# A change to a kernel

A Trainium2 kernel in Tile. Each change is traced through the code before it is run; then its result is given, and at the end why.

## The inputs

From the reference program:

~~~python
D_MODEL = 1024
BATCH = 1
SEQ = 1024
DEPTH = 2
DEC_BATCH = 1
DEC_SEQ = 32
PAST_LEN = 256
CHUNK = 64
N_A = DEPTH // 2
N_B = DEPTH - N_A
POOL_WINDOWS = (2, 4, 8, 16)
POOL_GROUP = D_MODEL // 8
POOL_WIDTH = 4 * POOL_GROUP
POOL_HIST = max(POOL_WINDOWS) - 1
N_DIFF_HEADS = 4
DIFF_HEAD_DIM = D_MODEL // 16
DIFF_V_DIM = 2 * DIFF_HEAD_DIM
DIFF_Q_WIDTH = N_DIFF_HEADS * 2 * DIFF_HEAD_DIM
DIFF_OUT_WIDTH = N_DIFF_HEADS * DIFF_V_DIM
N_MEM = 256
N_MEM_HEADS = 4
MEM_HEAD_DIM = D_MODEL // 8
MEM_WIDTH = N_MEM_HEADS * MEM_HEAD_DIM
MIX_IN = POOL_WIDTH + MEM_WIDTH
MIX_OUT = POOL_WIDTH + MEM_WIDTH
D_FF = 4 * D_MODEL
Q_BLOCK = 128
EPS = 1e-6
kernel_name = "yoco_pool_diffattn_streaming_step"
_drawn_inputs = setup_inputs
def setup_inputs(seed: int = 0) -> dict:
    key = jax.random.key(seed)
    ks = iter(jax.random.split(key, 32))
    f32 = jnp.float32
    nrm = lambda shape, s=1.0: jax.random.normal(next(ks), shape, f32) * s
    gain = lambda shape: 1.0 + 0.05 * jax.random.normal(next(ks), shape, f32)
    return {
        "x_prompt": nrm((BATCH, SEQ, D_MODEL)),
        "x_sample": nrm((DEC_BATCH, DEC_SEQ, D_MODEL)),
        "mem_prompt": nrm((BATCH, N_MEM, D_MODEL)),
        "cache_k": nrm((DEC_BATCH, PAST_LEN, N_DIFF_HEADS, DIFF_V_DIM)),
        "cache_v": nrm((DEC_BATCH, PAST_LEN, N_DIFF_HEADS, DIFF_V_DIM)),
        "cache_mem_k": nrm((DEPTH, DEC_BATCH, N_MEM, N_MEM_HEADS, MEM_HEAD_DIM)),
        "cache_mem_v": nrm((DEPTH, DEC_BATCH, N_MEM, N_MEM_HEADS, MEM_HEAD_DIM)),
        "state_pool": nrm((N_A, DEC_BATCH, POOL_HIST, POOL_WIDTH)),
        "g_attn": gain((DEPTH, D_MODEL)),
        "w_in": nrm((DEPTH, D_MODEL, MIX_IN), D_MODEL ** -0.5),
        "w_out": nrm((DEPTH, MIX_OUT, D_MODEL), MIX_OUT ** -0.5),
        "g_mem": gain((DEPTH, D_MODEL)),
        "w_mem_kv": nrm((DEPTH, D_MODEL, 2 * MEM_WIDTH), D_MODEL ** -0.5),
        "g_ffn": gain((DEPTH, D_MODEL)),
        "w_ff1": nrm((DEPTH, D_MODEL, D_FF), D_MODEL ** -0.5),
        "w_ff2": nrm((DEPTH, D_FF, D_MODEL), D_FF ** -0.5),
        "w_pool": nrm((N_A, 4, POOL_GROUP, POOL_GROUP), POOL_GROUP ** -0.5),
        "pool_scale": gain((N_A, POOL_WIDTH)),
        "lambda_qk": nrm((N_B, 4, DIFF_HEAD_DIM), 0.1),
        "g_subln": gain((N_B, DIFF_V_DIM)),
        "g_kv": gain((D_MODEL,)),
        "w_kv": nrm((D_MODEL, 2 * N_DIFF_HEADS * DIFF_V_DIM), D_MODEL ** -0.5),
        "g_final": gain((D_MODEL,)),
    }
def setup_inputs(seed=0):
    import zlib
    import numpy as np
    out = dict(_drawn_inputs(seed))
    spreads = {}
    factors = {'g_subln': 4.257}
    for name, (base, spread) in spreads.items():
        noise = np.random.default_rng([zlib.crc32(name.encode()), seed]).standard_normal(out[name].shape)
        drawn = base * np.exp(spread * noise) if base else spread * noise
        out[name] = __import__('jax').numpy.asarray(drawn.astype(out[name].dtype))
    for name, factor in factors.items():
        out[name] = (out[name] * factor).astype(out[name].dtype)
    return out
~~~

## The kernel

This version passes the check below. Parts that the changes do not touch are left out, as marked.

~~~python
import math
from contextlib import ExitStack
import numpy as np
import concourse.bass as bass
import concourse.tile as tile
from concourse import mybir
F32 = mybir.dt.float32
F32R = mybir.dt.float32r
AF = mybir.ActivationFunctionType
ALU = mybir.AluOpType
AX = mybir.AxisListType
D = 1024
SEQ = 1024
NS = 32
NT = SEQ + NS
GW = 352
# ... lines 17 to 22 left out
SC_MEM = 128.0 ** -0.5
SC_DIFF = 64.0 ** -0.5
NB = 16
YOFF = 896
GA, GM, GF, GKV, GFIN, PSC, GSUB = 0, 16, 32, 48, 56, 64, 68
class Kern:
    def __init__(self, ctx, tc, t):
        self.ctx, self.tc, self.nc, self.t = ctx, tc, tc.nc, t
    def mm3(self, ps, ah, al, bh, bl, first, last):
        mm = self.nc.tensor.matmul
        mm(ps, lhsT=ah, rhs=bh, start=first, stop=False)
        mm(ps, lhsT=ah, rhs=bl, start=False, stop=False)
        mm(ps, lhsT=al, rhs=bh, start=False, stop=last)
# ... lines 36 to 57 stand in the diff
    def g_dense(self, ps, W, g):
        hi, lo = W
        for c in range(C):
            self.mm3(ps, hi[:, c, :], lo[:, c, :], self.xh[g][:, c, :], self.xl[g][:, c, :],
                     c == 0, c == C - 1)
            yield 0.45
    def stile(self):
        return self.sctile()[:, :512]
    def mmtile(self):
        return self.psum.tile([128, 512], F32, tag="mm", name="mm", bufs=2)
    def dntile(self):
        return self.psum.tile([128, 512], F32, tag="dn", name="dn", bufs=2)
    def sctile(self):
        return self.psum.tile([128, 1024], F32, tag="sc", name="sc", bufs=2)
    def alloc_x(self, g):
        h = self.xpool.tile([128, C, GW], F32R, tag=f"xh{g}", name=f"xh{g}")
        l = self.xpool.tile([128, C, GW], F32R, tag=f"xl{g}", name=f"xl{g}")
        self.xh[g], self.xl[g] = h, l
# ... lines 76 to 83 left out
    def rstd(self, acc, n, pool, r, tile=None, tags=(("rs_a", 1), ("rs_y", 1))):
        nc = self.nc
        N = r.shape[-1]
        ps = (tile or self.stile)()[:, :N]
        nc.tensor.matmul(ps, lhsT=self.ones, rhs=acc, start=True, stop=True)
        a, y = [pool.tile([128, N], F32, tag=tag, name=tag, bufs=bufs) for tag, bufs in tags]
        eps = self.epsc
        nc.scalar.activation(y, ps, AF.Ln, bias=eps, scale=1.0 / n)
        nc.scalar.activation(a, ps, AF.Identity, bias=eps, scale=1.0 / n)
        nc.scalar.activation(y, y, AF.Exp, scale=-0.5)
        nc.scalar.activation(r, y, AF.Square)
        nc.vector.scalar_tensor_tensor(r, a, -0.5, r, ALU.mult, ALU.mult)
        nc.vector.scalar_tensor_tensor(r, r, 1.5, y, ALU.add, ALU.mult)
# ... lines 97 to 107 stand in the diff
        nc.scalar.preload_act_table_set("natural_log_exp_and_others")
        self.wpool = ctx.enter_context(tc.tile_pool(name="wpool", bufs=1))
        self.xpool = ctx.enter_context(tc.tile_pool(name="xpool", bufs=1))
        self.xh, self.xl, self.rs = [None] * NG, [None] * NG, [None] * NG
        b = self.base
        self.gains = b.tile([128, 69], F32, name="gains")
        nc.sync.dma_start(self.gains, t["gains"])
        self.ones = b.tile([128, 128], F32, name="ones")
        nc.vector.memset(self.ones, 1.0)
        self.epsc = b.tile([128, 1], F32, name="epsc")
        nc.vector.memset(self.epsc, EPS)
        self.kscr = [[self.dram.tile([128, 256], F32, name=f"kscr{l}{h}") for h in range(4)] for l in range(2)]
        self.vscr = [[self.dram.tile([128, 2, 128], F32, name=f"vscr{l}{h}") for h in range(4)] for l in range(2)]
        self.oscr = [[self.dram.tile([128, NT], F32, name=f"oscr{l}{c}") for c in range(8)] for l in range(2)]
        self.xscr = [self.dram.tile([128, C, GW], F32, name=f"xscr{g}") for g in range(NG)]
    def setup_late(self):
# ... lines 124 to 128 left out
        for i in range(0, 1152, 1024):
            n = min(1024, 1152 - i)
            dt = self.wpool.tile([128, 1024], F32, tag="wraw", name="dt", bufs=2)
            nc.sync.dma_start(dt[:, :n], t["dtab"][:, i:i + n])
            nc.gpsimd.tensor_copy(self.dtab[:, i:i + n], dt[:, :n])
        for h in range(4):
            nc.gpsimd.tensor_scalar(self.slid[:, h, :], self.ident, 8.0 * SLOPES[h], 1.0, ALU.mult, ALU.mult)
        lq = self.wpool.tile([128, 512], F32, tag="wraw", name="lq", bufs=2)
# ... lines 137 to 139 left out
        nc.vector.tensor_tensor(pr, lv[:, :, 0, :], lv[:, :, 1, :], ALU.mult)
# ... lines 141 to 145 left out
        nc.vector.tensor_scalar(self.lam, ex[:, 0:1], ex[:, 1:2], LAM_INIT, ALU.subtract, ALU.add)
        self.gsub = b.tile([128, 1], F32, name="gsub")
        nc.vector.tensor_scalar(self.gsub, self.gains[:, GSUB:GSUB + 1], 1.0 - LAM_INIT, None, ALU.mult)
# ... lines 149 to 153 left out
        acc = p.tile([128, 256], F32, tag="mks", name="macc", bufs=2)
        for c in range(C):
            self.sumsq_add(acc, self.mx[:, c, :], c == 0, p, 256, "mvs")
        self.rstd(acc, D, p, self.mr, None, (("mvs", 2), ("mvs", 2)))
    def mem_gain(self, l, p):
        nc = self.nc
        self.mh = p.tile([128, C, 256], F32R, tag="mh", name="mh")
        self.ml = p.tile([128, C, 256], F32R, tag="ml", name="ml")
        for c in range(C):
            k = GM + 8 * l + c
            g = self.gains[:, k:k + 1]
            nc.scalar.mul(self.mh[:, c, :], self.mx[:, c, :], g)
            nc.vector.scalar_tensor_tensor(self.ml[:, c, :], self.mx[:, c, :], g, self.mh[:, c, :].bitcast(F32),
# ... lines 167 to 173 stand in the diff
            yield 0.33
        s = p.tile([128, 256], F32, tag="mks", name="mks", bufs=2)
        nc.vector.tensor_tensor(s, ps, self.mr, ALU.mult)
        if j < 4:
            nc.sync.dma_start(t["mem_k"][l, j], s)
            nc.sync.dma_start(self.kscr[l][j], s)
            return
        yield 0.0
        pt = self.dntile()[:, :256]
        for a in range(2):
            nc.tensor.transpose(pt[:, 128 * a:128 * a + 128], s[:, 128 * a:128 * a + 128], self.ident)
        s2 = p.tile([128, 2, 128], F32, tag="mvs", name="mvs", bufs=2)
        nc.scalar.copy(s2.rearrange("p a b -> p (a b)"), pt)
        nc.sync.dma_start(t["mem_v"][l, j - 4], s2)
# ... lines 188 to 194 stand in the diff
        for g in range(NG):
            ps = self.dntile()[:, :GW]
            yield from self.g_dense(ps, W, g)
            qf = p.tile([128, GW], F32, tag="qf", name="qf", bufs=2)
            nc.vector.tensor_tensor(qf, ps, self.rs[g], ALU.mult)
            for a, lo, hi in ((0, 0, 512), (1, 512, SEQ)):
                lo, hi = max(lo, g * GW), min(hi, (g + 1) * GW)
                if lo < hi:
                    s = slice(lo - 512 * a, hi - 512 * a)
                    self.split(q[a][:, 0, s], q[a][:, 1, s], qf[:, lo - g * GW:hi - g * GW], nc.gpsimd)
            if g == NG - 1:
                nc.gpsimd.tensor_copy(qs[:, h, :], qf[:, GW - NS:])
        out[h] = q
    def mem_load_kv(self, l, h, p):
# ... lines 209 to 213 left out
        self.split(k[:, 0], k[:, 1], kr)
        vr = p.tile([128, 2, 128], F32, tag="mkr", name="mvr", bufs=1)
        nc.sync.dma_start(vr, self.vscr[l][h])
        self.split(v[:, 0], v[:, 1], vr)
        return k, v
    def mem_scores(self, p, kv, q, key):
        nc = self.nc
        k = kv[0]
        sc = self.sctile()
# ... lines 223 to 228 left out
        for i in range(4):
            v4 = pr[:, 256 * i:256 * i + 256]
            nc.gpsimd.tensor_scalar(v4, v4, rs[:, i:i + 1], 1.0, ALU.mult, ALU.mult)
# ... lines 232 to 234 left out
    def mem_values(self, l, h, half, p, kv, pr):
# ... lines 236 to 238 left out
        for a in range(2):
# ... lines 240 to 245 left out
            self.split(ph, pl, pt)
            parts.append((ph, pl))
# ... lines 248 to 255 left out
    def mem_sample(self, l, p, qs):
        nc, t = self.nc, self.t
        if l:
            kv = p.tile([128, 2, 4, 256], F32, tag="v", name="kvm", bufs=1)
            kc, vc = kv[:, 0], kv[:, 1].rearrange("p h (a e) -> p h a e", a=2)
        else:
            kc = self.qp.tile([128, 4, 256], F32, tag="q", name="mkc", bufs=self.nq)
            vc = self.qp.tile([128, 4, 2, 128], F32, tag="q", name="mvc", bufs=self.nq)
        nc.scalar.dma_start(kc, t["cmk"][l])
        nc.scalar.dma_start(vc, t["cmv"][l])
        yield from self.wait(3)
        sc = self.stile()
        for h in range(4):
            nc.tensor.matmul(sc[NS * h:NS * h + NS, :256], lhsT=qs[:, h, :], rhs=kc[:, h, :], start=True, stop=True)
        pr, rs = self.softmax(p, sc, 128, 1, 256, SC_MEM)
        nc.gpsimd.tensor_scalar(pr, pr, rs[:, 0:1], 1.0, ALU.mult, ALU.mult)
        yield from self.wait(4)
        pt = self.mmtile()[:, :256]
        for a in range(2):
            nc.tensor.transpose(pt[:, 128 * a:128 * a + 128], pr[:, 128 * a:128 * a + 128], self.ident)
        aT = p.tile([128, 256], F32, tag="aTh", name="msT", bufs=2)
        nc.scalar.copy(aT, pt)
        yield from self.wait(2)
        po = self.mmtile()[:, :128]
        for h in range(4):
            for a in range(2):
                b = 128 * a + NS * h
                nc.tensor.matmul(po[:, NS * h:NS * h + NS], lhsT=vc[:, h, a, :], rhs=aT[:, b:b + NS],
                                 start=a == 0, stop=a == 1)
        o = p.tile([128, 4, NS], F32, tag="os", name="oss", bufs=2)
        nc.scalar.copy(o.rearrange("p a b -> p (a b)"), po)
        for h in range(4):
            nc.sync.dma_start(self.oscr[l][4 + h][:, SEQ:], o[:, h, :])
# ... lines 289 to 296 stand in the diff
                yield from self.backlog(1)
                yield from self.mem_scores(p, kv, qq[h][half], ("m", l, h, half))
                self.later(2, self.mem_values(l, h, half, p, kv, self.mem_pr))
    def until(self, key):
        while key not in self.done:
            yield None
    def wait(self, w):
        while w > 0:
            yield 1.0
            w -= 1.0
    def drive(self, units, fill, ratio):
        self.queue, self.side, self.round = [], [], 0
        for unit in units:
            while self.step(unit, fill, ratio):
                pass
        idle = iter(())
        while self.queue or self.side:
            self.step(idle, fill, ratio)
    def step(self, unit, fill, ratio):
        w = next(unit, None)
        alive = w is not None
        owed = w or 0.0
        while self.queue and self.queue[0][0] <= self.round:
            t = next(self.queue[0][1], None)
            if t is None:
                self.queue.pop(0)
                continue
            owed += t
            break
        for x in list(self.side):
            t = next(x, None)
            if t is None:
# ... lines 329 to 333 left out
        while owed > 0:
            t = next(fill, -1.0)
            if t is None or t < 0:
                break
            owed -= t
        return alive
    def backlog(self, n):
        while len(self.queue) > n:
            yield 0.3
    def later(self, rounds, gen):
        self.queue.append((self.round + rounds, gen))
    def need(self, fill, where, k):
        while k not in where:
            t = next(fill, 0.0)
            assert t is not None or k in where
    def softmax(self, p, sc, P, n, W, scale, tag="pA3"):
        nc = self.nc
        st = p.tile([128, 16], F32, tag="st", name="st", bufs=4)
        pr = p.tile([128, n * W], F32, tag=tag, name="pr", bufs=2)
        nc.vector.tensor_reduce(st[:P, 0:n], sc[:P, :n * W].rearrange("p (a b) -> p a b", a=n), AX.X, ALU.max)
        nc.vector.tensor_scalar(st[:P, 4:4 + n], st[:P, 0:n], -scale, None, ALU.mult)
        for i in range(n):
            s = slice(W * i, W * i + W)
            nc.scalar.activation(pr[:P, s], sc[:P, s], AF.Exp, bias=st[:P, 4 + i:5 + i], scale=scale,
                                 accum_out=st[:P, 8 + i:9 + i])
        nc.vector.reciprocal(st[:P, 12:12 + n], st[:P, 8:8 + n])
        return pr, st[:, 12:16]
    def pool_tile(self, g):
        nc, t = self.nc, self.t
        U = self.qp.tile([128, 30 + SEQ + NS], F32, tag="q", name="U", bufs=self.nq)
        nc.gpsimd.memset(U[:, 0:15], 0.0)
        nc.sync.dma_start(U[:, 15 + SEQ:30 + SEQ], t["hist"][g])
        return U
    def pool_dense(self, W, U, gg, tile=None):
        nc = self.nc
        ps = (tile or self.dntile)()[:, :GW]
        yield from self.g_dense(ps, W, gg)
        n = min(GW, SEQ - gg * GW)
# ... lines 372 to 383 stand in the diff
        E = 30 + SEQ + NS
        nc.sync.dma_start(t["pool_p"][g], U[:, SEQ:SEQ + 15])
        nc.sync.dma_start(t["pool_s"][g], U[:, SEQ + 15 + NS:])
        src = U
        for k in range(g + 1):
            lo, sh = (2 << k) - 1, 1 << k
            dst = self.qp.tile([128, E], F32, tag="q", name="S", bufs=self.nq)
            (nc.gpsimd if g else nc.vector).tensor_tensor(dst[:, lo:], src[:, lo:], src[:, lo - sh:E - sh], ALU.add)
            src = dst
        df = src
        e = p.tile([128, 16], F32, tag="edge", name="edge", bufs=1)
        nc.vector.tensor_tensor(e[:, :w], src[:, 15:15 + w], self.icnt[:, :w], ALU.mult)
        nc.vector.scalar_tensor_tensor(df[:, 15:15 + SEQ], src[:, 15:15 + SEQ], 1.0 / w, U[:, 15:15 + SEQ],
                                       ALU.mult, ALU.subtract)
        nc.vector.scalar_tensor_tensor(df[:, 30 + SEQ:], src[:, 30 + SEQ:], 1.0 / w, U[:, 30 + SEQ:],
                                       ALU.mult, ALU.subtract)
        nc.vector.tensor_tensor(df[:, 15:14 + w], e[:, :w - 1], U[:, 15:14 + w], ALU.subtract)
        dh = self.qp.tile([128, NT], F32R, tag="q", name="dh", bufs=self.nq)
        dl = self.qp.tile([128, NT], F32R, tag="q", name="dl", bufs=self.nq)
        self.split(dh[:, :SEQ], dl[:, :SEQ], df[:, 15:15 + SEQ])
        self.split(dh[:, SEQ:], dl[:, SEQ:], df[:, 30 + SEQ:])
        out[g] = (dh, dl)
    def pool_out(self, g, p, d):
        dh, dl = d
        nc = self.nc
        sc = self.gains[:, PSC + g:PSC + g + 1]
        for gg in range(NG):
            s = slice(gg * GW, (gg + 1) * GW)
            ps = self.mmtile()[:, :GW]
            self.mm3(ps, self.wph[:, g, :], self.wpl[:, g, :], dh[:, s], dl[:, s], True, True)
            o = p.tile([128, GW], F32, tag="os", name="po", bufs=2)
# ... lines 415 to 421 stand in the diff
            self.claim(p, (("qf", GW, 2), ("st", 16, 4), ("pA3", 1024, 2), ("aTh", 512, 2), ("aTl", 512, 2),
# ... lines 423 to 428 stand in the diff
                        pass
            wr = p.tile([128, 4, 128], F32, tag="pA3", name="wpr", bufs=2)
            self.wph = p.tile([128, 4, 128], F32R, name="wph")
            self.wpl = p.tile([128, 4, 128], F32R, name="wpl")
            nc.sync.dma_start(wr, t["w_pool"])
            self.split(self.wph, self.wpl, wr)
# ... lines 435 to 481 stand in the diff
        for g in range(NG):
            ps = self.dntile()[:, :GW]
# ... lines 484 to 490 stand in the diff
            yield from self.g_dense(ps, W, g)
            qf = p.tile([128, GW], F32, tag="qf", name="qf", bufs=2)
            nc.vector.tensor_tensor(qf, ps, self.rs[g], ALU.mult)
            lo, end = g * GW, min((g + 1) * GW, SEQ)
            if h:
                yield from self.until(("s", h - 1, (end - 1) // 256))
            while lo < end:
                n = lo // 256
                hi = min(end, 256 * (n + 1))
                s = slice(lo - 256 * n, hi - 256 * n)
                if len(Q) == n:
                    Q.append(self.qp.tile([128, 2, 2, 256], F32R, tag="q", name="Q", bufs=self.nq))
                q = Q[n]
                for c in range(2):
                    b = slice(64 * c, 64 * c + 64)
                    self.split(q[b, c, 0, s], q[b, c, 1, s], qf[b, lo - g * GW:hi - g * GW], nc.gpsimd)
                lo = hi
                if hi == 256 * (n + 1):
# ... lines 509 to 515 left out
    def diff_keys(self, h, d, p, smp):
# ... lines 517 to 520 left out
        for a in range(4):
# ... lines 522 to 524 left out
            nc.vector.tensor_tensor(KS[64:128, 0, s], kst[0:64, s], KSf[0:64, 0, s], ALU.subtract)
            nc.vector.tensor_tensor(KS[0:64, 1, s], kst[64:128, s], KSf[64:128, 1, s], ALU.subtract)
        d["KS"] = KS
        nc.gpsimd.tensor_copy(smp["k"][:, h, :], kst[:, SEQ:])
    def diff_vals(self, h, d, p, smp):
# ... lines 530 to 533 left out
        for b in range(2):
# ... lines 535 to 538 left out
            self.split(V[:, 0, 4 * b:4 * b + 4, :].rearrange("p a b -> p (a b)"),
# ... lines 540 to 546 left out
    def combine(self, p, P, W, p0, p1, r0, lr1):
        nc = self.nc
        nc.gpsimd.tensor_scalar(p1[:P, :W], p1[:P, :W], lr1, 1.0, ALU.mult, ALU.mult)
        nc.vector.scalar_tensor_tensor(p0[:P, :W], p0[:P, :W], r0, p1[:P, :W], ALU.mult, ALU.subtract)
    def diff_scores(self, h, pair, p, d, A):
        nc = self.nc
        Wk = 256 * (pair + 1)
        q = d["Q"][pair]
        KS = d["KS"]
        for i in (2 * pair, 2 * pair + 1):
# ... lines 557 to 559 left out
            for c in range(2):
                sc = self.sctile()
# ... lines 562 to 569 left out
                nc.vector.tensor_scalar(st[:, 2 + c:3 + c], st[:, c:c + 1], -SC_DIFF, None, ALU.mult)
                pr = p.tile([128, Wk], F32, tag="p1" if c else f"pA{2 + pair % 2}", name="pr", bufs=1 if c else 2)
                nc.scalar.activation(pr[:, :Wk], sc[:, :Wk], AF.Exp, bias=st[:, 2 + c:3 + c], scale=SC_DIFF,
                                     accum_out=st[:, 4 + c:5 + c])
                prs.append(pr)
                if c == 0:
                    yield 0.33 * (pair + 1)
            nc.vector.reciprocal(st[:, 6:8], st[:, 4:6])
            nc.vector.tensor_scalar(st[:, 7:8], st[:, 7:8], self.lam, None, ALU.mult)
            self.combine(p, 128, Wk, prs[0], prs[1], st[:, 6:7], st[:, 7:8])
            A.append(prs[0])
            if i % 2:
                self.done.add(("s", h, pair))
            yield 0.33 * (pair + 1)
    def diff_values(self, h, pair, p, d, A):
        nc = self.nc
        V = d["V"]
        nk = 2 * (pair + 1)
        po = None
        for kk in range(0, nk + 2, 2):
            if kk:
                if po is None:
# ... lines 592 to 596 left out
            if kk < nk:
# ... lines 598 to 605 left out
                self.split(ah, al, pt)
# ... lines 607 to 609 left out
        s = slice(256 * pair, 256 * pair + 256)
        self.side.append(self.subln(p, of, 256, lambda o: nc.sync.dma_start(self.oscr[1][h][:, s], o)))
        yield 0.6
    def subln(self, p, of, n, store):
# ... lines 614 to 616 left out
        yield from self.wait(2)
        r = p.tile([128, n], F32, tag="rs_r", name="rs_r", bufs=1)
        self.rstd(sq, 128, p, r, self.mmtile)
        nc.vector.scalar_tensor_tensor(of, of, self.gsub, r, ALU.mult, ALU.mult)
        store(of)
        yield 0.4
    def diff_sample(self, p, smp):
        nc, t = self.nc, self.t
        sc = self.sctile()
# ... lines 626 to 629 left out
        yield from self.wait(3)
# ... lines 631 to 642 left out
        nc.vector.tensor_scalar(rs[:, 1:2], rs[:, 1:2], self.lam, None, ALU.mult)
        self.combine(p, 128, 288, pr[:, 0:288], pr[:, 288:576], rs[:, 0:1], rs[:, 1:2])
        yield from self.wait(5)
# ... lines 646 to 652 left out
        yield from self.wait(2)
# ... lines 654 to 667 left out
        yield from self.subln(p, of, 128, store)
    def diff_unit(self, p, fill, dd, smp):
        for h in range(4):
            self.need(fill, dd, h)
            d = dd[h]
            self.diff_keys(h, d, p, smp)
            if h:
                yield from self.wait(2)
            self.later(0, self.diff_vals(h, d, p, smp))
            for pair in range(4):
                A = []
                yield from self.backlog(2)
                yield from self.diff_scores(h, pair, p, d, A)
                self.later(3, self.diff_values(h, pair, p, d, A))
        self.side.append(self.diff_sample(p, smp))
    def mix1(self):
        self.nq, self.nmk = 4, 1
        with self.tc.tile_pool(name="att1", bufs=1, reuse_waits="tile") as p, \
                ExitStack():
            dd, qq = {}, {}
# ... lines 688 to 693 left out
            qs = p.tile([128, 4, NS], F32, name="mqs")
            self.claim(p, (("ks", 2048, 1), ("kst", NT, 1), ("vst", NT, 1), ("pA2", 768, 2),
                           ("p1", 1024, 1), ("v", 2048, 1)))
            fill = self.fill1(p, dd, qq, smp, qs)
            self.drive([self.diff_unit(p, fill, dd, smp), self.mem_unit(1, p, fill, qq, self.mem_sample(1, p, qs))], fill, 0.8)
    def fill1(self, p, dd, qq, smp, qs):
        for h in range(4):
            yield from self.diff_project(h, p, dd, smp)
        gates = [[("s", 3, 1)], [("s", 3, 3)], [("m", 1, 0, 1)], [("m", 1, 1, 1)]]
        for h in range(4):
            yield from self.mem_project(1, h, p, qq, qs, gates[h])
    def tail(self, l):
        nc, t = self.nc, self.t
        with self.tc.tile_pool(name=f"ff{l}", bufs=1, reuse_waits="tile") as p:
            xin = t["xT"] if l == 0 else self.xscr
            with self.tc.tile_pool(name=f"out{l}", bufs=1, reuse_waits="tile") as po:
                po.tile([128, 1900], F32, name="pad")
                o = [po.tile([128, 8, GW], F32, name=f"o{g}") for g in range(NG)]
                for cs in (range(7), range(7, 8)):
                    for g in range(NG):
                        for c in cs:
                            nc.sync.dma_start(o[g][:, c, :], self.oscr[l][c][:, g * GW:(g + 1) * GW])
                for g in range(NG):
                    self.alloc_x(g)
                    for c in range(8):
                        self.take(o[g][:, c, :], g, c)
                x = [p.tile([128, C, GW], F32, name=f"x{g}") for g in range(NG)]
                acc = [p.tile([128, GW], F32, name=f"acc{g}") for g in range(NG)]
                self.claim(p, (("sq", GW, 2), ("relu", GW, 2), ("h2f", GW, 2)))
                for g in range(NG):
                    nc.sync.dma_start(x[g][:, 0:3], xin[g][:, 0:3])
# ... lines 725 to 741 stand in the diff
    def ff(self, l, p, ph, x, acc):
        nc, t = self.nc, self.t
        h2 = self.ff1(l, 0, p, ph)
        for b in range(NB - 1):
# ... lines 746 to 753 stand in the diff
                for j in range(8):
                    ps = self.mmtile()[:, :GW]
                    for i, row in enumerate(rows):
                        self.mm3(ps, W[i][0][:, j, :], W[i][1][:, j, :], row[g][0], row[g][1],
                                 i == 0, i == len(rows) - 1)
                    xj = x[g][:, j, :]
                    nc.vector.tensor_tensor(xj, xj, ps, ALU.add)
                    if last:
                        self.sumsq_add(acc[g], xj, j == 0, p)
                    if last and l == 0:
                        self.take(xj, g, j)
                    elif last:
                        k = GFIN + j
                        nc.scalar.mul(xj, xj, self.gains[:, k:k + 1])
                if last:
                    r = self.new_rs(g)
                    self.rstd(acc[g], D, p, r)
                    if l == 0:
                        nc.sync.dma_start(self.xscr[g], x[g])
                    else:
                        for c in range(C):
                            xc = x[g][:, c, :]
                            (nc.gpsimd if c % 3 == 2 else nc.vector).tensor_tensor(xc, xc, r, ALU.mult)
                            nc.sync.dma_start(t["y"][g, :, c], xc)
            h2 = nxt
    def ff1(self, l, b, p, ph):
# ... lines 780 to 786 stand in the diff
                self.dense(ps, W, g)
                u = p.tile([128, GW], F32, tag="relu", name="relu", bufs=2)
                nc.vector.scalar_tensor_tensor(u, ps, 0.0, self.rs[g], ALU.max, ALU.mult)
                f = p.tile([128, GW], F32, tag="h2f", name="h2f", bufs=2)
                nc.scalar.activation(f, u, AF.Square)
                hi = ph.tile([128, GW], F32R, tag="h2h", name="h2h", bufs=12)
                lo = ph.tile([128, GW], F32R, tag="h2l", name="h2l", bufs=12)
                self.split(hi, lo, f, nc.gpsimd)
                row.append((hi, lo))
            out.append(row)
        return out
    def x_dma(self, g, xg):
        nc, t = self.nc, self.t
        for a in range(4):
            nc.sync.dma_start(xg[:, 2 * a:2 * a + 2], t["xT"][g, :, 2 * a:2 * a + 2])
# ... lines 802 to 808 stand in the diff
        for c in range(C):
            if c % 2 == 0:
                self.sumsq_add(acc, xg[:, c, :], c == 0, p)
            else:
                sq = p.tile([128, GW], F32, tag="sqp", name="sqp", bufs=2)
                nc.gpsimd.tensor_tensor(sq, xg[:, c, :], xg[:, c, :], ALU.mult)
                nc.vector.tensor_tensor(acc, acc, sq, ALU.add)
        self.rstd(acc, D, p, self.new_rs(g))
    def start(self):
# ... lines 818 to 845 stand in the diff
def _tables():
    ident = np.eye(128, dtype=np.float32)
    pidx = np.arange(128)[:, None]
    y = np.arange(1152)[None, :] - YOFF
    dtab = -np.abs(pidx - y).astype(np.float32)
    vis = (y // 64) <= (pidx // 64)
    dtab = np.where(vis, dtab, np.float32(-2.0 ** 100)).astype(np.float32)
    dists = -np.abs(PAST + np.arange(NS)[:, None] - np.arange(PAST + NS)[None, :]).astype(np.float32)
    dists = np.concatenate([dists * np.float32(8.0 * s) for s in SLOPES])
    icnt = np.broadcast_to((1.0 / np.arange(1, 17, dtype=np.float32)).astype(np.float32), (128, 16))
    return {"ident": ident, "dtab": dtab, "dists": dists, "icnt": np.ascontiguousarray(icnt)}
def _pack_in(w):
    d, n = w.shape
# ... lines 859 to 864 left out
def kernel(**inputs):
    import concourse.bacc as bacc
    from concourse.bass_utils import run_bass_kernel_spmd
# ... lines 868 to 871 left out
    arr["gains"] = _cols(a["g_attn"], a["g_mem"], a["g_ffn"], a["g_kv"], a["g_final"], a["pool_scale"], a["g_subln"])
    arr["lam"] = a["lambda_qk"].reshape(256)
    arr["w_in"] = np.concatenate([_pack_in(a["w_in"][l]) for l in range(2)])
    arr["w_out"] = np.concatenate([_pack_in(a["w_out"][l]) for l in range(2)])
    arr["w_mem"] = np.concatenate([_pack_in(a["w_mem_kv"][l]) for l in range(2)])
    arr["w_kv"] = _pack_in(a["w_kv"])
    arr["w_ff1"] = np.concatenate([_pack_in(a["w_ff1"][l]) for l in range(2)])
    arr["w_ff2"] = a["w_ff2"].reshape(64, 128, D)
# ... lines 880 to 909 left out
~~~

## The check

Each version is built for the chip and then run in the instruction-level simulator with its race detector on. The run must end, and the outputs must be finite and agree with the reference within bounds. A version can fail by a data race, a semaphore race, a deadlock, NaN or inf, wrong values, a read of memory that it has not written, or a refusal by the build. The simulator fills memory that was never written with NaN and refuses most reads of bytes that still belong to an earlier tile. Tile gives a tile its slot at its first write; tiles of one tag take their slots in the order in which the code first writes them, while other ready work may be reordered; a deadlock over slots is found when the kernel is built.

## Change 1, to the kernel above

~~~diff
--- before.py
+++ after.py
@@ -36,22 +36,63 @@
     def split(self, hi, lo, src, lo_eng=None):
         self.nc.scalar.copy(hi, src)
         (lo_eng or self.nc.vector).tensor_tensor(lo, src, hi.bitcast(F32), ALU.subtract)
-    def prep_load(self, src):
-        raw = self.wpool.tile([128, 8, 128], F32, tag="wraw", name="wraw", bufs=2)
-        self.nc.sync.dma_start(raw.rearrange("p a b -> p (a b)"), src)
-        return raw
-    def prep(self, src, gcol=None, lo_eng=None, raw=None):
-        nc = self.nc
-        if raw is None:
-            raw = self.prep_load(src)
+    def weights(self):
+        t, v, g = self.t, self.nc.vector, self.nc.gpsimd
+        for k in (0, 1, 2, 3):
+            yield t["w_in"][k], None, v if k == 0 else g
+        for j in range(8):
+            yield t["w_mem"][j], None, v
+        yield t["w_in"][4], None, g
+        yield t["w_in"][5], None, g
+        for j in range(4):
+            yield t["w_mem"][8 + j], None, v
+        yield t["w_in"][6], None, g
+        yield t["w_in"][7], None, g
+        for j in range(4, 8):
+            yield t["w_mem"][8 + j], None, v
+        for l in range(2):
+            if l:
+                for h in range(4):
+                    yield t["w_kv"][h], GKV, g
+                    yield t["w_kv"][4 + h], GKV, g
+                    yield t["w_in"][8 + h], GA + 8, g
+                for h in range(4):
+                    yield t["w_in"][12 + h], GA + 8, g
+            for j in range(8):
+                yield t["w_out"][8 * l + j], None, g
+            yield from ((t["w_ff1"][32 * l + i], None, g) for i in range(2))
+            for b in range(NB - 1):
+                yield from ((t["w_ff1"][32 * l + 2 * b + 2 + i], None, g) for i in range(2))
+                n = 4 if b == NB - 2 else 2
+                yield from ((t["w_ff2"][32 * l + 2 * b + i], None, g) for i in range(n))
+    def weight_load(self):
+        w = next(self.wlist, None)
+        if w is not None:
+            raw = self.wpool.tile([128, 8, 128], F32, tag="wraw", name="wraw", bufs=2)
+            self.nc.sync.dma_start(raw.rearrange("p a b -> p (a b)"), w[0])
+            self.wraw.append((raw,) + w[1:])
+    def weight_split(self):
+        nc = self.nc
+        if not self.wraw:
+            self.weight_load()
+        if not self.wraw:
+            return
+        raw, gcol, eng = self.wraw.pop(0)
         if gcol is not None:
             g = self.gains[:, gcol:gcol + 8].unsqueeze(2).broadcast_to([128, 8, 128])
-            (lo_eng or nc.gpsimd).tensor_tensor(raw, raw, g, ALU.mult)
+            nc.gpsimd.tensor_tensor(raw, raw, g, ALU.mult)
         hi = self.wpool.tile([128, 8, 128], F32R, tag="whi", name="whi", bufs=4)
         lo = self.wpool.tile([128, 8, 128], F32R, tag="wlo", name="wlo", bufs=4)
         nc.scalar.copy(hi, raw)
-        (lo_eng or nc.gpsimd).tensor_tensor(lo, raw, hi.bitcast(F32), ALU.subtract)
-        return hi, lo
+        eng.tensor_tensor(lo, raw, hi.bitcast(F32), ALU.subtract)
+        self.wready.append((hi, lo))
+    def weight(self):
+        while len(self.wready) < 1 + self.ahead:
+            n = len(self.wready)
+            self.weight_split()
+            if len(self.wready) == n:
+                break
+        return self.wready.pop(0)
     def dense(self, ps, W, g):
         for _ in self.g_dense(ps, W, g):
             pass
@@ -97,11 +138,19 @@
     def new_rs(self, g):
         self.rs[g] = self.xpool.tile([128, GW], F32, tag=f"rs{g}", name=f"rs{g}")
         return self.rs[g]
-    def take(self, x, g, c):
-        self.split(self.xh[g][:, c, :], self.xl[g][:, c, :], x, self.nc.gpsimd if c % 2 else self.nc.vector)
+    def take(self, x, g, c, gcol=None):
+        h, lo = self.xh[g][:, c, :], self.xl[g][:, c, :]
+        if gcol is None:
+            self.split(h, lo, x, self.nc.gpsimd if c % 2 else self.nc.vector)
+            return
+        gain = self.gains[:, gcol + c:gcol + c + 1]
+        self.nc.scalar.mul(h, x, gain)
+        self.nc.vector.scalar_tensor_tensor(lo, x, gain, h.bitcast(F32), ALU.mult, ALU.subtract)
     def setup(self):
         nc, t, ctx, tc = self.nc, self.t, self.ctx, self.tc
         self.done = set()
+        self.pu = {}
+        self.wlist, self.wraw, self.wready, self.ahead = self.weights(), [], [], 1
         self.base = ctx.enter_context(tc.tile_pool(name="base", bufs=1))
         self.psum = ctx.enter_context(tc.tile_pool(name="psum", bufs=1, space=bass.MemoryType.PSUM))
         self.dram = ctx.enter_context(tc.tile_pool(name="dram", bufs=1, space=bass.MemoryType.DRAM))
@@ -167,7 +216,7 @@
                                            ALU.mult, ALU.subtract)
     def mem_kv(self, l, j, p):
         nc, t = self.nc, self.t
-        hi, lo = self.prep(t["w_mem"][8 * l + j], None, nc.vector)
+        hi, lo = self.weight()
         ps = self.dntile()[:, :256]
         for c in range(C):
             self.mm3(ps, hi[:, c, :], lo[:, c, :], self.mh[:, c, :], self.ml[:, c, :], c == 0, c == C - 1)
@@ -188,7 +237,7 @@
         nc.sync.dma_start(self.vscr[l][j - 4], s2)
     def mem_project(self, l, h, p, out, qs, gate=()):
         nc = self.nc
-        W = self.prep(self.t["w_in"][8 * l + 4 + h], GA + 8 * l)
+        W = self.weight()
         for key in gate:
             yield from self.until(key)
         q = [self.qp.tile([128, 2, 512], F32R, tag="q", name="mq", bufs=self.nq) for a in range(2)]
@@ -289,8 +338,8 @@
         yield 0.6
     def mem_unit(self, l, p, fill, qq, sample):
         for h in range(4):
+            self.need(fill, qq, h)
             kv = self.mem_load_kv(l, h, p)
-            self.need(fill, qq, h)
             if h == 3:
                 self.side.append(sample)
             for half in range(2):
@@ -372,12 +421,12 @@
         nc.vector.tensor_tensor(U[:, 15 + gg * GW:15 + gg * GW + n], ps[:, :n], self.rs[gg][:, :n], ALU.mult)
         if n < GW:
             nc.vector.tensor_tensor(U[:, 30 + SEQ:], ps[:, n:], self.rs[gg][:, n:], ALU.mult)
-    def pool_project(self, g, p, out):
-        W = self.prep(self.t["w_in"][g], GA)
+    def pool_project(self, g, p):
+        W = self.weight()
         U = self.pool_tile(g)
         for gg in range(NG):
             yield from self.pool_dense(W, U, gg)
-        self.pool_diff(g, p, U, out)
+        self.pu[g] = U
     def pool_diff(self, g, p, U, out):
         nc, t = self.nc, self.t
         w = 2 << g
@@ -415,7 +464,7 @@
             nc.scalar.mul(o, ps, sc)
             nc.sync.dma_start(self.oscr[0][g][:, s], o)
             yield 0.45
-    def mix0(self, W, U):
+    def mix0(self, U):
         nc, t = self.nc, self.t
         with self.tc.tile_pool(name="att0", bufs=1, reuse_waits="tile") as p:
             qs = p.tile([128, 4, NS], F32, name="mqs")
@@ -423,6 +472,7 @@
                            ("mkr", 256, 1), ("mk", 512, 1), ("mv", 512, 1), ("os", 512, 2)))
             self.icnt = p.tile([128, 16], F32, name="icnt")
             nc.sync.dma_start(self.icnt, t["icnt"])
+            W = [self.weight() for _ in range(2)]
             for gg in range(NG):
                 for g in range(2):
                     for _ in self.pool_dense(W[g], U[g], gg, self.mmtile if g else self.dntile):
@@ -435,47 +485,52 @@
             dd, qq = {}, {}
             with self.tc.tile_pool(name="mem", bufs=1, reuse_waits="tile") as mp:
                 self.mem_load(mp)
-                for g in range(2):
-                    self.pool_diff(g, p, U[g], dd)
-                self.mix0_drive(p, mp, dd, qq, qs)
+                self.mix0_drive(p, mp, dd, qq, qs, U)
     def claim(self, p, tags):
         for tag, n, bufs in tags:
             p.tile([128, n], F32, tag=tag, name=tag, bufs=bufs)
-    def mix0_drive(self, p, mp, dd, qq, qs):
-        fill = self.fill0(p, mp, dd, qq, qs)
-        def pools():
-            for g in range(4):
-                self.need(fill, dd, g)
-                yield from self.wait(6 + g)
-                yield from self.pool_out(g, p, dd[g])
-        self.drive([pools(), self.mem_unit(0, p, fill, qq, self.mem_sample(0, p, qs))], fill, 1.3)
+    def mix0_drive(self, p, mp, dd, qq, qs, U):
+        fill = self.fill0(p, mp, dd, qq, qs, U)
+        self.drive([self.mem_unit(0, p, fill, qq, self.mem_sample(0, p, qs))], fill, 1.9)
         for w in fill:
             assert w is not None
-    def fill0(self, p, mp, dd, qq, qs):
+    def fill0(self, p, mp, dd, qq, qs, U):
+        self.pool_diff(0, p, U[0], dd)
+        yield from self.pool_project(2, p)
         self.mem_rstd(mp)
         self.mem_gain(0, mp)
-        yield from self.pool_project(2, p, dd)
-        for j in range(8):
+        yield from self.pool_out(0, p, dd[0])
+        self.pool_diff(1, p, U[1], dd)
+        yield from self.pool_project(3, p)
+        yield from self.pool_out(1, p, dd[1])
+        self.pool_diff(2, p, self.pu[2], dd)
+        for j in range(4):
             yield from self.mem_kv(0, j, mp)
-        yield from self.pool_project(3, p, dd)
+        yield from self.pool_out(2, p, dd[2])
+        self.pool_diff(3, p, self.pu[3], dd)
+        for j in range(4, 8):
+            yield from self.mem_kv(0, j, mp)
+        yield from self.pool_out(3, p, dd[3])
         yield from self.mem_project(0, 0, p, qq, qs)
         yield from self.mem_project(0, 1, p, qq, qs)
         self.mem_gain(1, mp)
-        for h in (2, 3):
-            for j in range(4):
-                yield from self.mem_kv(1, 4 * h - 8 + j, mp)
-            yield from self.mem_project(0, h, p, qq, qs, [("m", 0, h - 2, 0)])
+        for j in range(4):
+            yield from self.mem_kv(1, j, mp)
+        yield from self.mem_project(0, 2, p, qq, qs)
+        yield from self.mem_project(0, 3, p, qq, qs, [("m", 0, 0, 1)])
+        for j in range(4, 8):
+            yield from self.mem_kv(1, j, mp)
         self.setup_late()
     def diff_project(self, h, p, out, smp):
         nc, t = self.nc, self.t
-        W = self.prep(t["w_kv"][h], GKV)
+        W = self.weight()
         kst = p.tile([128, NT], F32, tag="kst", name="kst", bufs=1)
         for g in range(NG):
             ps = self.dntile()[:, :GW]
             yield from self.g_dense(ps, W, g)
             nc.vector.tensor_tensor(kst[:, g * GW:(g + 1) * GW], ps, self.rs[g], ALU.mult)
         nc.sync.dma_start(t["kT"][h], kst)
-        W = self.prep(t["w_kv"][4 + h], GKV)
+        W = self.weight()
         if h:
             yield from self.until(("v", h - 1))
         vst = p.tile([128, NT], F32, tag="vst", name="vst", bufs=1)
@@ -484,7 +539,7 @@
             yield from self.g_dense(ps, W, g)
             nc.vector.tensor_tensor(vst[:, g * GW:(g + 1) * GW], ps, self.rs[g], ALU.mult)
         nc.sync.dma_start(t["vT"][h], vst)
-        W = self.prep(t["w_in"][8 + h], GA + 8)
+        W = self.weight()
         Q = []
         for g in range(NG):
             ps = self.dntile()[:, :GW]
@@ -725,17 +780,22 @@
                 for g in range(NG):
                     nc.sync.dma_start(x[g][:, 3:8], xin[g][:, 3:8])
                 for js in ((0, 1, 2), (3, 4, 5), (6, 7)):
-                    W = {j: self.prep(t["w_out"][8 * l + j]) for j in js}
+                    W = {j: self.weight() for j in js}
                     for g in range(NG):
                         for j in js:
-                            ps = self.dntile()[:, :GW]
+                            k = 3 * g + j
+                            if js[0] == 0 and 2 <= k < 6:
+                                pair = self.sctile() if k % 2 == 0 else pair
+                                ps = pair[:, 512 * (k % 2):512 * (k % 2) + GW]
+                            else:
+                                ps = self.dntile()[:, :GW]
                             self.dense(ps, W[j], g)
                             nc.vector.tensor_tensor(x[g][:, j, :], x[g][:, j, :], ps, ALU.add)
                             self.sumsq_add(acc[g], x[g][:, j, :], j == 0, p)
                         if js[-1] == 7:
                             self.alloc_x(g)
                             for c in range(8):
-                                self.take(x[g][:, c, :], g, c)
+                                self.take(x[g][:, c, :], g, c, GF + 8 * l)
                             self.rstd(acc[g], D, p, self.new_rs(g))
             with self.tc.tile_pool(name=f"h2{l}", bufs=1, reuse_waits="tile") as ph:
                 self.ff(l, p, ph, x, acc)
@@ -746,8 +806,7 @@
             nxt = self.ff1(l, b + 1, p, ph)
             last = b == NB - 2
             rows = h2 + nxt if last else h2
-            f = 32 * l + 2 * b
-            W = [self.prep(t["w_ff2"][f + i]) for i in range(len(rows))]
+            W = [self.weight() for _ in rows]
             for g in range(NG):
                 if last and l == 0:
                     self.alloc_x(g)
@@ -780,7 +839,7 @@
         nc, t = self.nc, self.t
         out = []
         for i in range(2):
-            W = self.prep(t["w_ff1"][32 * l + 2 * b + i], GF + 8 * l)
+            W = self.weight()
             row = []
             for g in range(NG):
                 ps = self.dntile()[:, :GW]
@@ -802,7 +861,7 @@
     def x_split(self, g, xg):
         self.alloc_x(g)
         for c in range(C):
-            self.split(self.xh[g][:, c, :], self.xl[g][:, c, :], xg[:, c, :])
+            self.take(xg[:, c, :], g, c, GA)
     def x_rstd(self, g, xg, p):
         nc = self.nc
         acc = p.tile([128, GW], F32, name=f"acc{g}")
@@ -818,28 +877,28 @@
         nc, t, tc = self.nc, self.t, self.tc
         with tc.tile_pool(name="pre", bufs=1, reuse_waits="tile") as pre:
             x = [pre.tile([128, C, GW], F32, name=f"x{g}") for g in reversed(range(NG))][::-1]
-            raw = [self.prep_load(t["w_in"][0])]
+            self.weight_load()
             self.x_dma(0, x[0])
-            raw.append(self.prep_load(t["w_in"][1]))
+            self.weight_load()
             self.x_dma(1, x[1])
             self.x_dma(2, x[2])
             self.ident = self.base.tile([128, 128], F32, name="ident")
             nc.sync.dma_start(self.ident, t["ident"])
-            W = [self.prep(None, GA, nc.vector, raw[0])]
+            self.weight_split()
             self.x_split(0, x[0])
-            W.append(self.prep(None, GA, None, raw[1]))
+            self.weight_split()
             self.x_rstd(0, x[0], pre)
             self.x_split(1, x[1])
             self.x_rstd(1, x[1], pre)
             self.x_split(2, x[2])
             self.x_rstd(2, x[2], pre)
-        return W
     def run(self):
         self.setup()
         self.nq, self.nmk = 6, 1
         with self.tc.tile_pool(name="mq0", bufs=1, reuse_waits="tile") as self.qp:
             U = [self.pool_tile(g) for g in range(2)]
-            self.mix0(self.start(), U)
+            self.start()
+            self.mix0(U)
         self.tail(0)
         self.mix1()
         self.tail(1)
~~~

### Trace

1. Hunks in order.
- `prep`/`prep_load` become `weights`, `weight_load`, `weight_split`, `weight`; tags wraw (2), whi (4), wlo (4).
- `take` gains a `gcol` form; `setup` adds `pu`, `wlist`, `wraw`, `wready`, `ahead=1`.
- `mem_kv`, `mem_project` call `self.weight()`.
- `mem_unit`: `need` goes before `mem_load_kv`.
- `pool_project` stores U in `self.pu[g]` and no longer calls `pool_diff`.
- `mix0` takes two weights itself; `pool_diff` moves into `fill0`.
- `mix0_drive` loses the `pools` unit; `fill0` is reordered (tag q, 6 slots; tags mh, ml).
- `diff_project`: three `weight()` calls.
- `tail`: `weight()`, four psum tiles from tag sc, `take` with GF + 8l.
- `ff`, `ff1`: `weight()`. `x_split`: `take` with GA. `start`, `run`: no W passed.

2. Does the list order equal the consumption order? Layer 0: `mix0` pops w_in 0, 1. `fill0` pops w_in 2 and 3 (`pool_project`), w_mem 0..3, w_mem 4..7, w_in 4, w_in 5, w_mem 8..11, w_in 6, w_in 7, w_mem 12..15. `weights()` yields w_in 0..3, w_mem 0..7, w_in 4, 5, w_mem 8..11, w_in 6, 7, w_mem 12..15. These are equal. The mem unit never pops a weight, so interleaving cannot disturb the order.

3. Tail: `js` gives w_out 8l+0..7. `ff` first calls ff1(0), items 32l+0,1. At b=0: ff1 items 32l+2,3, then w_ff2 32l+0,1. At b=7: 32l+16,17, then 32l+14,15. At b=14: 32l+30,31, then four, 32l+28..31; the list has `n = 4 if b == NB - 2`, and NB-2 is 14. Layer 1: per h w_kv[h], w_kv[4+h], w_in[8+h], then w_in[12+h] by `mem_project(1,h)`. `fill1` runs those in the same order. All 32 ff1 and 32 ff2 items per layer are covered.

4. The end of the list: `next(self.wlist, None)` gives None, `wraw` stays empty, `weight_split` returns, and the `len == n` test breaks. At the last four calls `wready` holds one item before the call, then f1, f2, f3 are added, and the fourth call pops f3. No pop from an empty list.

5. Are gains applied once each? w_in layer 0 has None, and `x_split` scales x by GA + c; both `pool_project` and `mem_project(0,·)` read that xh/xl. Layer 0's end uses `self.take(xj, g, j)` with no gain, and the list gives GKV and GA+8 for w_kv and w_in 8..15. ff1 has None while `take(..., GF + 8 * l)` scales by columns 32+c or 40+c, inside 0..68. w_out consumes `take(o...)` with no gain and list None. w_mem has None, its gain sitting in `mem_gain`. `x_rstd` and `acc` read the unscaled x, which is what the RMS norm needs, and x itself is not overwritten, so the residual holds.

6. New operands: `scalar.mul(h, x, gain)` with a [128,1] SBUF scalar and F32R output, then `scalar_tensor_tensor(lo, x, gain, h.bitcast(F32), mult, subtract)` on the vector engine. This is the form `mem_gain` has. Sources and targets are all SBUF at start partition 0, so there is no differing quadrant. `gains` is written by the DMA in `setup` before `start`. The gain multiply of a raw weight is on gpsimd, SBUF only. Legal.

7. Slots of whi. After `start`, wready = [w0,w1]. The first `weight()` pops w0; the second splits w2 and pops w1: three live. `pool_project(2)` splits w3 after every read of w0 and w1 is written: fine. Tail, first group: three popped plus one ahead = 4 of 4. Second group's split needs w_out[0]'s slot, whose matmuls are all earlier in the code.

8. The layer 0 step b=14 is different. wready = [f0]; four calls split f1, f2, f3 and then w_kv[0]: five tiles for four slots. w_kv[0]'s `nc.scalar.copy(hi, raw)` needs f0's slot, and f0's matmuls for g=0..2 are written later. Is that a cycle? The copy gets its slot only at first write and waits for f0's release. f0's matmuls need W[0..3] (all written before), rows in h2h/h2l (already written), and mm slots drained by `tensor_tensor(xj, xj, ps, ALU.add)` on vector. The following `take` for l=0 needs xh{g} free; its readers are the ff1 matmuls, written earlier. None of these reads w_kv[0], and none needs wraw or another whi tile. Ready work may pass the blocked copy, so f0 is released after g=2 and the copy follows. The raw tile holds one of two wraw slots meanwhile, and the next wraw item is first asked for in `mix1`. There is lost overlap, but no circular wait. For l=1 the list is exhausted, so the case does not arise.

9. Tag q, six slots, by hand. U0, U1. `pool_diff(0)`: S, dh, dl: 5, then U0 and S are finished, leaving U1, dh0, dl0. U2: 4. `pool_out(0)` frees two. `pool_diff(1)`: peak U1, U2, S, dh, dl = 5. U3 is added with U2, dh1, dl1: 4. `pool_out(1)`, then `pool_diff(2)`: U2, U3, S, dh, dl = 5. `pool_diff(3)`: U3, S, dh, dl after dh2/dl2 are read. Then mq for heads 0, 1, 2: six. Head 3 waits with gate ("m",0,0,1) until both halves of head 0 have been scored. `mem_sample` takes two at h==3, when heads 0..2 are scored and head 3 holds two. It fits at every point.

10. Can `need` trip its assertion? For h=0, 1, 2 no gate lies before the key. For h=3 the unit has already run both halves of head 0, so `until` yields nothing provided the scores set the key; that line is left out, but the unchanged head 3 path in layer 1 relies on the same key form. In layer 1, gates ("s",3,1) and ("s",3,3) come from the finished diff unit, and heads 2 and 3 wait on heads 0 and 1.

11. DRAM reads: does `mem_load_kv(0,h)` follow its writers in the code? `kscr[0][h]` and `vscr[0][h]` are written by mem_kv(0,0..7), all before `mem_project(0,0)` sets qq[0]; the load now stands after `self.need(fill, qq, h)`. With the old order of lines h=0 would have read an unwritten scratch; the swap closes that. Layer 1's scratch is written before `fill` is exhausted in `mix0_drive`.

12. mh/ml: `mem_gain(1)` follows all eight mem_kv(0,·), and mem_kv(1,·) follows it. mem_rstd precedes `mem_gain(0)` and every read of `mr`. dd[g] and pu[g] are set before each use; wph/wpl and icnt are written in `mix0` before the drive. `pool_out` writes oscr[0][0..3] before the tail.

13. PSUM in tail: k=2 and 4 make a new `sctile`, k=3 and 5 use columns 512..863, the second 2 KiB bank. 352 columns stay inside one bank. Each group starts with c==0, in its own bank, so no `first_mm` clears the neighbour's bits (the Trainium skill, PSUM page: the cleared region is one whole bank). A vector read of the first half meets a matmul only in another bank. Tag totals remain 2+2+4 = 8 banks. `pair` is bound at k=2 before k=3.

14. Weighing. No certain fault was found. The riskiest access is the fifth whi tile at layer 0, b=14; it closes because nothing between it and f0's last matmul, `self.mm3(ps, W[i][0][:, j, :], ...)`, depends on it. If it failed it would be a slot deadlock at build. Unseen lines of `mem_load_kv` and `step` leave a smaller doubt. The forecast is a pass.

Verdict before the run: it passes the check (chance of passing: 80 in 100).

### Result

The version passed the check.

## Why change 1 passed

A near version produced NaN or inf:

~~~text
NonfiniteError: kscr00_76 has 32768 nan elements, 100%
~~~

From that version to this one:

~~~diff
--- before.py
+++ after.py
@@ -339,6 +339,6 @@
     def mem_unit(self, l, p, fill, qq, sample):
         for h in range(4):
+            self.need(fill, qq, h)
             kv = self.mem_load_kv(l, h, p)
-            self.need(fill, qq, h)
             if h == 3:
                 self.side.append(sample)
~~~

The change drops the `pools()` unit. It ran first, and it could not get past `self.need(fill, dd, g)` at g = 3 until the old `fill0` was past all eight `mem_kv(0, j, mp)`. That protected `mem_load_kv` in the earlier passing kernel, even though the load stood before its own `need`.

Now `mem_unit` is the only unit, and no step of `fill` has run when it starts. `self.need(fill, qq, h)` therefore has to come first. `qq[0]` is set at the end of `mem_project(0, 0, ...)`, which follows `mem_kv(0, 0..7)`, so the writes `nc.sync.dma_start(self.kscr[l][j], s)` and those of `vscr` are traced before the loads. Tile can then order each load after its write.

In the near version the load for l = 0, h = 0 is traced before any write to `kscr[0][0]`, so it has no earlier write to wait for. The message says so: `kscr00_76` has 32768 NaN elements, exactly the 128 × 256 of that tile, 100%. The only lines that differ are these two. The rule comes from the code plus the checker's NaN fill of unwritten memory: program order in the trace decides which write a read depends on. On a chip the read would return old DRAM bytes (not run).

The trace in hindsight. Step 11 decided it: it names the writers of `kscr[0][h]`, the read, and says the old order "would have read an unwritten scratch", which the near run confirms. Step 14 ranks the fifth whi tile as riskiest instead; the pass shows that the build finds no slot cycle there.

One false step. Step 1 says "four psum tiles from tag sc"; `self.sctile()` is called for k = 2 and k = 4, so two tiles carry four outputs, as step 13 has it.

Step 10 leans on the left-out line that sets the score key, and step 14 leaves doubt on unseen lines of `mem_load_kv` and `step`; the result settles both for this check.

To carry over. When a change removes or reorders generator units that pull a shared fill, check for each DRAM scratch read that the writes are still traced first, and which `need` call now guarantees it.
